# A change to a kernel

A Trainium2 kernel in Tile. Each change is traced through the code before it is run; then its result is given, and at the end why.

## The inputs

From the reference program:

~~~python
D_MODEL = 1024
BATCH = 1
SEQ = 1024
DEPTH = 1
GRID_W = 64
CTX_LEN = 256
MIX_W = D_MODEL
NA_HEADS = 8
NA_HEAD_DIM = 64
NA_W = NA_HEADS * NA_HEAD_DIM
NA_KH = 8
NA_KW = 16
SGU_GROUPS = 8
SGU_W = MIX_W - NA_W
SGU_GROUP_DIM = SGU_W // SGU_GROUPS
SGU_CHUNK = 128
IN_COLS = 3 * NA_W + 2 * SGU_W
N_GROUPS = 4
EXPERTS_PER_GROUP = 4
N_EXPERTS = N_GROUPS * EXPERTS_PER_GROUP
TOP_K = 2
D_EXPERT = D_MODEL // 2
N_MOD = 6
EPS = 1e-6
kernel_name = "hybrid_na_sgu_hmoe_dit"
_drawn_inputs = setup_inputs
def setup_inputs(seed: int = 0) -> dict:
    key = jax.random.key(seed)
    ks = jax.random.split(key, 22)
    def nrm(k, shape, s):
        return jax.random.normal(k, shape, jnp.float32) * s
    return {
        'x': nrm(ks[0], (BATCH, SEQ, D_MODEL), 1.0),
        'c': nrm(ks[1], (BATCH, D_MODEL), 1.0),
        'ctx': nrm(ks[2], (BATCH, CTX_LEN, D_MODEL), 1.0),
        'c_ctx': nrm(ks[3], (D_MODEL,), 1.0),
        'w_ada': nrm(ks[4], (DEPTH, D_MODEL, N_MOD * D_MODEL), 0.5 * D_MODEL ** -0.5),
        'b_ada': nrm(ks[5], (DEPTH, N_MOD * D_MODEL), 0.02),
        'w_in': nrm(ks[6], (DEPTH, D_MODEL, IN_COLS), D_MODEL ** -0.5),
        'q_gain': 1.0 + nrm(ks[7], (DEPTH, NA_HEAD_DIM), 0.02),
        'k_gain': 1.0 + nrm(ks[8], (DEPTH, NA_HEAD_DIM), 0.02),
        'rpb': nrm(ks[9], (DEPTH, NA_HEADS, 2 * NA_KH - 1, 2 * NA_KW - 1), 0.1),
        'sgu_ln': 1.0 + nrm(ks[10], (DEPTH, SGU_W), 0.02),
        'sgu_w': nrm(ks[11], (DEPTH, SGU_GROUPS, SGU_CHUNK, SGU_CHUNK), SGU_CHUNK ** -0.5),
        'sgu_b': 1.0 + nrm(ks[12], (DEPTH, SGU_GROUPS, SGU_CHUNK), 0.02),
        'out_gain': 1.0 + nrm(ks[13], (DEPTH, MIX_W), 0.02),
        'w_out': nrm(ks[14], (DEPTH, MIX_W, D_MODEL), MIX_W ** -0.5),
        'rg_w': nrm(ks[15], (DEPTH, D_MODEL, N_GROUPS), D_MODEL ** -0.5),
        'rg_b': nrm(ks[16], (DEPTH, N_GROUPS), 0.01),
        're_w': nrm(ks[17], (DEPTH, N_GROUPS, D_MODEL, EXPERTS_PER_GROUP), D_MODEL ** -0.5),
        're_b': nrm(ks[18], (DEPTH, N_GROUPS, EXPERTS_PER_GROUP), 0.01),
        'w1': nrm(ks[19], (DEPTH, N_EXPERTS, D_MODEL, D_EXPERT), D_MODEL ** -0.5),
        'w3': nrm(ks[20], (DEPTH, N_EXPERTS, D_MODEL, D_EXPERT), D_MODEL ** -0.5),
        'w2': nrm(ks[21], (DEPTH, N_EXPERTS, D_EXPERT, D_MODEL), D_EXPERT ** -0.5),
    }
def setup_inputs(seed=0):
    import zlib
    import numpy as np
    out = dict(_drawn_inputs(seed))
    spreads = {}
    factors = {'q_gain': 8.0,
     'k_gain': 8.0,
     'rpb': 8.0,
     'sgu_ln': 200.0,
     'sgu_b': 200.0,
     'out_gain': 53.275,
     'rg_b': 200.0,
     're_b': 200.0,
     'rg_w': 3.852,
     're_w': 4.886,
     'w1': 3.775,
     'w3': 3.497,
     'w2': 3.492}
    for name, (base, spread) in spreads.items():
        noise = np.random.default_rng([zlib.crc32(name.encode()), seed]).standard_normal(out[name].shape)
        drawn = base * np.exp(spread * noise) if base else spread * noise
        out[name] = __import__('jax').numpy.asarray(drawn.astype(out[name].dtype))
    for name, factor in factors.items():
        out[name] = (out[name] * factor).astype(out[name].dtype)
    return out
~~~

## The kernel

This version passes the check below. Parts that the changes do not touch are left out, as marked.

~~~python
import math
from contextlib import ExitStack
import numpy as np
import concourse.bass as bass
import concourse.tile as tile
from concourse import mybir
from concourse._compat import with_exitstack
from concourse.masks import make_identity
F32 = mybir.dt.float32
F32R = mybir.dt.float32r
BF16 = mybir.dt.bfloat16
I32 = mybir.dt.int32
AF = mybir.ActivationFunctionType
ALU = mybir.AluOpType
AX = mybir.AxisListType.X
PSUM = bass.MemoryType.PSUM
DRAM = bass.MemoryType.DRAM
P = 128
D = 1024
T = 1024
NT = T // P
NC = 256 // P
H = 8
KD = D // P
E = 16
EPS = 1e-6
NEG = -1e30
LK = 640
def _ap(src, offset, dims):
    return bass.AP(tensor=src.tensor, offset=src.offset + offset, ap=dims)
@with_exitstack
def hybrid_layer_kernel(ctx, tc, a, out):
    nc = tc.nc
    def pool(name, bufs=1, side="left", space=None):
        kw = dict(name=name, bufs=bufs)
        if space is not None:
            kw["space"] = space
            if space == PSUM:
                kw["reuse_waits"] = "tile"
        else:
            kw["side"] = side
            kw["reuse_waits"] = "tile"
        return tc.tile_pool(**kw)
    dram = ctx.enter_context(pool("dram", space=DRAM))
    vsD = dram.tile([T, 512], F32, name="vsD")
    mixD = dram.tile([T, 512], F32, name="mixD")
    vD = dram.tile([T, 512], F32, name="vD")
    qD = dram.tile([T, D], F32, name="qD")
    yD = dram.tile([T, D], F32, name="yD")
    hfD = dram.tile([T + P, D], F32, name="hfD")
    lD = [dram.tile([P * P, 2], I32, name=f"lD{i}") for i in range(2)]
    cst = ctx.enter_context(pool("cst"))
    ident = cst.tile([P, P], F32, name="ident")
    make_identity(nc, ident)
    nhalf = cst.tile([P, 8], F32, name="nhalf")
    nc.gpsimd.memset(nhalf, -0.5)
    sT = cst.tile([P, KD, 2], F32, name="sT")
    nc.sync.dma_start(sT, a["condT"])
    tri = cst.tile([P, P], BF16, name="tri")
    onesb = cst.tile([P, P], BF16, name="onesb")
    nc.gpsimd.memset(onesb, 1.0)
    onesf = cst.tile([P, P], F32, name="onesf")
    nc.gpsimd.memset(onesf, 1.0)
    nc.scalar.activation(sT, sT, AF.Silu)
    onesr = cst.tile([P, P], F32R, name="onesr")
    nc.scalar.activation(onesr, onesf, AF.Copy)
    def rsqrt(r, ss, scale, eps, n=1):
        nc.vector.tensor_scalar(r, ss, scale, eps, op0=ALU.mult, op1=ALU.add)
        nc.gpsimd.tensor_tensor(r, r, nhalf[:, :n], op=ALU.pow)
    def mm3(po, xh, xl, wh, wl, first, last):
        nc.tensor.matmul(po, xh, wh, start=first, stop=False)
        nc.tensor.matmul(po, xh, wl, start=False, stop=False)
        nc.tensor.matmul(po, xl, wh, start=False, stop=last)
# ... lines 74 to 81 left out
    acc2 = bcp.tile([P, 2, D], F32, name="acc2")
# ... lines 83 to 91 left out
    warm = pst.tile([P, 512], F32, tag="tr", name="warm")
    for _ in range(40):
        nc.tensor.matmul(warm[:, 0:P], onesb, onesb, start=True, stop=True)
    bA = wp.tile([2, 2 * D], F32, name="bA")
    bAr = []
    bm = wp.tile([2, 1], F32, name="bm")
    nc.gpsimd.iota(bm, pattern=[[0, 1]], base=0, channel_multiplier=-1, allow_small_or_imprecise_dtypes=True)
    sB = wp.tile([P, KD, P], F32, name="sB")
    for c in range(2):
        nc.vector.tensor_copy(sB[:, :, c * 64:(c + 1) * 64], sT[:, :, c:c + 1].to_broadcast([P, KD, 64]))
    sgb = cst.tile([P, H], F32, name="sgb")
    qg = cst.tile([P, 2], F32, name="qg")
    rw = cst.tile([P, KD, 20], F32, name="rw")
    rb = cst.tile([P, 20], F32, name="rb")
    kc = cst.tile([P, 36], F32, name="kc")
    gain = cst.tile([P, 1], F32, name="gain")
    trif = xp.tile([P, P], F32, name="trif")
    zero = xp.tile([P, 512], F32, name="zero")
    nc.gpsimd.memset(zero, 0.0)
    l0 = xp.tile([P, P, 2], I32, name="l0")
    nc.gpsimd.memset(l0, 0)
    l1 = zero.bitcast(I32)[:, 0:2 * P].rearrange("p (s c) -> p s c", c=2)
    pid = cst.tile([P, 1], I32, name="pid")
    nc.gpsimd.iota(pid, pattern=[[0, 1]], base=T, channel_multiplier=1)
    nc.gpsimd.tensor_copy(l0[:, :, 0], pid.to_broadcast([P, P]))
    def late_consts():
        nc.sync.dma_start(sgb, a["sgb"])
        nc.sync.dma_start(qg, a["qkg"])
        nc.sync.dma_start(rw, a["rw"].rearrange("(k p) n -> p k n", p=P))
        nc.sync.dma_start(rb, a["rb"])
        nc.sync.dma_start(kc, a["kc"])
        nc.sync.dma_start(trif, a["tri"])
        nc.gpsimd.tensor_copy(tri, trif)
    def zero_rows(i):
        if i < 2:
            for d in (hfD, out):
                nc.gpsimd.dma_start(d[T:T + P, i * 512:(i + 1) * 512], zero)
            nc.gpsimd.dma_start(lD[i].rearrange("(p s) c -> p s c", p=P), (l0, l1)[i])
        else:
            for h in range(2):
                nc.gpsimd.dma_start(hfD[(4 + i) * P:(5 + i) * P, h * 512:(h + 1) * 512], zero)
    GROUPS = [("v", 1024), ("k", 512), ("vs", 2048), ("q", 0), ("u", 1536)]
    raws = {}
    wsl = {}
    def w_load(g, k2):
        t = p1.tile([P, 2, 512], F32, tag="wraw", name="wraw", bufs=4)
        c0 = GROUPS[g][1]
        nc.sync.dma_start(t, a["w_in"][k2 * 256:(k2 + 1) * 256, c0:c0 + 512].rearrange("(k p) n -> p k n", p=P))
        raws[g, k2] = t
    def w_conv(g, k):
        if k % 2 == 0 and (g, k // 2) not in raws:
            w_load(g, k // 2)
        wsl[g, k] = w_split(raws[g, k // 2][:, k % 2, :])
    def w_split(r):
        hi = p1.tile([P, 512], F32R, tag="whi", name="whi", bufs=8)
        lo = p1.tile([P, 512], F32R, tag="wlo", name="wlo", bufs=8)
        nc.scalar.activation(hi, r, AF.Copy)
        nc.vector.tensor_tensor(lo, r, hi.bitcast(F32), op=ALU.subtract)
        return hi, lo
    xts = {}
    def x_load(t):
        xt = xp.tile([P, D], F32, tag="xt", name="xt", bufs=4)
        src = a["x"][t * P:(t + 1) * P, :] if t < NT else a["ctx"][(t - NT) * P:(t - NT + 1) * P, :]
        nc.sync.dma_start(xt, src)
        xts[t] = xt
    ada = [[xp.tile([P, D], F32, name=f"ada{c}{v}") for v in range(2)] for c in range(2)]
    hT = {t: tuple(hp.tile([P, KD, P], F32R, name=f"{n}{t}") for n in ("hhi", "hlo")) for t in range(NT)}
    sqs = {}
    def x_norm1(t):
        if t not in xts:
            x_load(t)
        junk = xp.tile([P, D], BF16, tag="junk", name="junk", bufs=1)
        ss = p1.tile([P, 1], F32, tag="ss", name="ss", bufs=4)
        nc.scalar.activation(junk, xts[t], AF.Square, accum_out=ss)
        rsqrt(ss, ss, 1.0 / D, EPS)
        sqs[t] = ss
    def x_norm2(t, part="ma", hf=None):
        xt = xts[t]
        c = 0 if t < NT else 1
        if "m" in part:
            nc.vector.scalar_tensor_tensor(xt, xt, sqs[t], ada[c][1], op0=ALU.mult, op1=ALU.mult)
        if "a" in part:
            sl = slice(0, D) if hf is None else slice(hf * 512, hf * 512 + 512)
            nc.vector.tensor_tensor(xt[:, sl], xt[:, sl], ada[c][0][:, sl], op=ALU.add)
    def x_T(t, halves=(0, 1)):
        xt = xts[t]
        if t not in hT:
            hT[t] = tuple(hcp[0].tile([P, KD, P], F32R, name=f"{n}{t}") for n in ("hhi", "hlo"))
        hi, lo = hT[t]
        for q in halves:
            tr = pst.tile([P, 4, P], F32, tag="tr", name="tr")
# ... lines 183 to 189 left out
    def ada_evac(c, v, hf, pa):
        sl = slice(c * 64, (c + 1) * 64)
        for o in range(2):
            nc.scalar.activation(ada[c][v][o * 64:(o + 1) * 64, hf * 512:hf * 512 + 512], pa[sl, :], AF.Identity,
                                 bias=onesf[sl, 0:1] if v else 0.0)
    blocks = ((1, 0), (1, 1), (0, 0), (0, 1))
    pas = []
    ada_w = {}
    def adaA_load(n):
        if n >= 16:
            return
        j, q = divmod(n, 4)
        v, hf = blocks[j]
        c0 = v * D + hf * 512
        wt = wp.tile([P, 2, 512], F32, tag="wada", name="wada", bufs=5)
        nc.sync.dma_start(wt, a["w_ada"][q * 256:(q + 1) * 256, c0:c0 + 512].rearrange("(k p) n -> p k n", p=P))
        ada_w[n] = wt
    def adaA_mm(n):
        j, q = divmod(n, 4)
        if q == 0:
            pas.append(pso.tile([P, 512], F32, tag="po", name="pa"))
        wt = ada_w.pop(n)
        for k in range(2):
            sk = q * 2 + k
            nc.tensor.matmul(pas[j], sB[:, sk, :], wt[:, k, :], start=sk == 0, stop=sk == KD - 1)
            if sk == 6:
                nc.tensor.matmul(pas[j], onesr[0:2, :], bAr[j], start=False, stop=False)
    def bias_split():
        for v, hf in blocks:
            b = bA[:, v * D + hf * 512:v * D + hf * 512 + 512]
            r = p1.tile([P, 512], F32R, tag="whi", name="bAr", bufs=8)[0:2, :]
            nc.scalar.activation(r, b, AF.Copy)
            nc.vector.scalar_tensor_tensor(r, r.bitcast(F32), bm, b, op0=ALU.mult, op1=ALU.add)
            bAr.append(r)
    MANUAL = {getattr(mybir.EngineType, n) for n in ("PE", "Activation", "DVE", "Pool", "SP")}
# ... lines 225 to 227 left out
    for n in range(5):
        adaA_load(n)
    side = {1: [bias_split, lambda: x_load(0)],
            4: [lambda: ada_evac(0, 1, 0, pas[0]), lambda: x_norm1(0)],
            5: [lambda: ada_evac(1, 1, 0, pas[0]), lambda: x_load(1)],
            8: [lambda: ada_evac(0, 1, 1, pas[1]), lambda: x_norm2(0, "m"), lambda: w_load(0, 0)],
            9: [lambda: ada_evac(1, 1, 1, pas[1]), lambda: x_norm1(1), lambda: w_load(0, 1)],
            10: [lambda: x_norm2(1, "m"), lambda: w_load(0, 2)],
            11: [lambda: w_load(0, 3), lambda: w_conv(0, 0), lambda: w_conv(0, 1)],
            12: [lambda: ada_evac(0, 0, 0, pas[2]), lambda: x_norm2(0, "a", 0), lambda: x_load(2)],
            13: [lambda: x_T(0, (0,)), lambda: x_norm2(1, "a", 0), lambda: w_conv(0, 2), lambda: w_conv(0, 3), lambda: x_load(3)],
            14: [lambda: w_conv(0, 4), lambda: x_T(1, (0,)), lambda: ada_evac(1, 0, 0, pas[2])],
            15: [late_consts]}
    for n in range(16):
# ... lines 242 to 263 left out
    def by_pos(d, t):
        aa, b = divmod(t, 4)
        return _ap(d, (b * 256 + aa * 4) * 512, [[8 * 512, 32], [512, 4], [1, 512]])
    def by_key(d, t):
        aa, b = divmod(t, 4)
        return _ap(d, (aa * 512 + b * 64) * 512, [[512, 64], [256 * 512, 2], [1, 512]])
    def post_vs(t, po):
        g = p1.tile([P, 512], F32, tag="wk", name="wk", bufs=4)
        nc.scalar.activation(g, po, AF.Gelu_apprx_tanh)
        st = p1.tile([P, 6], F32, tag="st", name="st", bufs=2)
        mv = p1.tile([P, 2], F32, tag="mv", name="mv", bufs=2)
        nc.vector.bn_stats(st, g)
        nc.vector.bn_aggr(mv, st)
        r = p1.tile([P, 1], F32, tag="ss", name="ss", bufs=4)
        rsqrt(r, mv[:, 1:2], 1.0, EPS)
        nc.vector.scalar_tensor_tensor(g, g, mv[:, 0:1], lng[0], op0=ALU.subtract, op1=ALU.mult)
        nc.vector.tensor_scalar(g, g, r, None, op0=ALU.mult)
        nc.gpsimd.dma_start(by_pos(vsD, t), g)
    def post_v(t, po):
        if t >= NT:
            nc.scalar.activation(Vc[:, t - NT, :], po, AF.Copy)
            return
        g = p1.tile([P, 512], F32, tag="wk", name="wk", bufs=4)
        nc.scalar.activation(g, po, AF.Copy)
        d = nc.gpsimd.dma_start(by_key(vD, t), g)
        if t >= 4:
            zero_rows(t - 4)
    def headnorm(po, then, dup=True):
        g = p1.tile([P, 512], F32, tag="wk", name="wk", bufs=4)
        ss = p1.tile([P, H], F32, tag="ss8", name="ss8", bufs=2)
# ... lines 294 to 296 left out
        def second():
            if dup:
                kn = knp[0].tile([P, H, 2, 64], F32, tag="kn", name="kn", bufs=1)
            else:
                kn = p1.tile([P, 512], F32, tag="wk", name="kq", bufs=4).rearrange("p (h s d) -> p h s d", h=H, s=1)
            nc.vector.tensor_tensor(kn[:, :, 0, :], po.rearrange("p (h d) -> p h d", h=H),
                                    ss[:, :, None].to_broadcast([P, H, 64]), op=ALU.mult)
            if dup:
                nc.vector.tensor_copy(kn[:, :, 1, :], kn[:, :, 0, :])
            return then(kn)
        return second
    def k_T(t, kn):
        for q in range(2):
            tr = pst.tile([P, 4, P], F32, tag="tr", name="tr")
            for i in range(4):
                nc.tensor.transpose(tr[:, i, :], kn[:, q * 4 + i, :, :], ident)
            if t < NT:
                aa, b = divmod(t, 4)
                dst = KS[:, q * 4:q * 4 + 4, 0:1024].rearrange("p h (g c) -> p h g c", g=4)[:, :, 2 * aa:2 * aa + 2, 64 * b:64 * b + 64]
                src = tr.rearrange("p h (c g) -> p h g c", g=2)
            else:
                c0 = 1024 + (t - NT) * P
                dst = KS[:, q * 4:q * 4 + 4, c0:c0 + P]
# ... lines 320 to 322 left out
    def post_k(t, po):
        return headnorm(po, lambda kn: (lambda: k_T(t, kn)))
    mixt = {}
    def mix_load(t):
        m = raw_slots[0][:, 512:1024] if t == NT - 1 else p1b[0].tile([P, 512], F32, tag="mx", name="mx", bufs=1)
        nc.sync.dma_start(m, by_pos(mixD, t))
        mixt[t] = m
    def sgu_norm(t, g):
        m = mixt.pop(t)
        nc.vector.tensor_tensor(g, g, m, op=ALU.mult)
        r = (p1 if t < NT - 1 else at0).tile([P, 1], F32, tag="ssu", name="ssu", bufs=2)
        nc.scalar.activation(m, g, AF.Square, accum_out=r)
        rsqrt(r, r, 1.0 / 512, EPS)
        def second():
            nc.vector.scalar_tensor_tensor(g, g, r, og[1], op0=ALU.mult, op1=ALU.mult)
            nc.sync.dma_start(yD[t * P:(t + 1) * P, 512:1024], g)
        return second
    def post_u(t, po):
        if t == NT - 1:
            return gelu_parts(t, po)
        g = p1.tile([P, 512], F32, tag="wk", name="wk", bufs=4)
        nc.scalar.activation(g, po, AF.Gelu_apprx_tanh)
        def first():
            f = sgu_norm(t, g)
            mix_load(t + 1)
            return f
        return first
    def gelu_parts(t, x):
        g = raw_slots[0][:, 0:512]
        def p1_():
            nc.scalar.activation(g, x, AF.Square)
            nc.vector.tensor_scalar(g, g, 0.044715, 1.0, op0=ALU.mult, op1=ALU.add)
        def p2_():
            nc.vector.tensor_tensor(g, g, x, op=ALU.mult)
            nc.scalar.activation(g, g, AF.Tanh, scale=math.sqrt(2.0 / math.pi))
        def p3_():
            nc.vector.scalar_tensor_tensor(g, g, 1.0, x, op0=ALU.add, op1=ALU.mult)
        def p4_():
            nc.vector.tensor_scalar(g, g, 0.5, None, op0=ALU.mult)
            tails.insert(0, sgu_norm(t, g))
        tails.extend([p1_, p2_, p3_, p4_])
    def post_q(t, po):
        def store(kn):
            eng = nc.sync if t < 5 else nc.gpsimd
            for i in range(2):
                eng.dma_start(qD[t * P:(t + 1) * P, :].rearrange("p (h s d) -> p h s d", h=H, s=2)[:, :, i, :], kn[:, :, 0, :])
        return headnorm(po, store, False)
# ... lines 370 to 373 left out
    def mix_start(f):
        if f == 0:
            mix["p"] = es_m.enter_context(pool("mixp", side="right"))
        sw = mix["p"].tile([P, 4, P], F32, name=f"sw{f}")
        va = mix["p"].tile([P, 8, 256], F32, name=f"va{f}")
        mix[f] = sw, va
        nc.sync.dma_start(sw, a["sgw"][4 * f:4 * f + 4].rearrange("h q p -> q h p"))
        nc.sync.dma_start(va, vsD.rearrange("(p n) c -> p n c", n=8)[:, :, f * 256:f * 256 + 256])
    def mix_run(f, h):
        sw, va = mix[f]
        po = pst.tile([P, 512], F32, tag="tr", name="po")
        nc.tensor.matmul(po, sw[:, h, :], va[:, :, h * 64:(h + 1) * 64], start=True, stop=True)
        nc.scalar.activation(va[:, :, h * 64:(h + 1) * 64], po.rearrange("p (n d) -> p n d", n=8), AF.Identity, bias=sgb[:, 4 * f + h:4 * f + h + 1])
        if h == 3:
            nc.sync.dma_start(mixD.rearrange("(p n) c -> p n c", n=8)[:, :, f * 256:f * 256 + 256], va)
            if f == 1:
                es_m.close()
    rowD = dram.tile([4, D], F32, name="rowD")
    ada_loads = [(v, k) for v in range(4) for k in range(KD)]
    ada_raw, splits, sums = [], [], []
    def ada_load():
        v, k = ada_loads.pop(0)
        if k == 0:
            nc.sync.dma_start(accs[v % 2], a["badaB"][v])
        t = p1.tile([P, 2, 512], F32, tag="wraw", name="wraw", bufs=4).rearrange("p a n -> p (a n)")
        nc.sync.dma_start(t, a["w_ada"][k * P:(k + 1) * P, (2 + v) * D:(3 + v) * D])
        ada_raw.append((v, k, t))
    def ada_acc():
        while ada_raw:
            v, k, t = ada_raw.pop(0)
            nc.vector.scalar_tensor_tensor(accs[v % 2], t, sT[:, k, 0:1], accs[v % 2], op0=ALU.mult, op1=ALU.add)
            if k == KD - 1:
                splits.append(v)
    def row_sum(v, i):
        x = accs[v % 2]
        sl = slice(i * 512, (i + 1) * 512)
        hl = p1.tile([P, 2, 512], F32, tag="wraw", name="wraw", bufs=4).bitcast(F32R)
# ... lines 411 to 413 left out
        def second():
            tr = pst.tile([P, 512], F32, tag="tr", name="tr")
            nc.tensor.matmul(tr, onesr, hi, start=True, stop=False)
            nc.tensor.matmul(tr, onesr, lo, start=False, stop=True)
            nc.scalar.activation(x[0:1, sl], tr[0:1, :], AF.Identity, bias=onesf[0:1, 0:1] if v == 2 else 0.0)
            if i == 1:
                nc.sync.dma_start(rowD[v:v + 1, :], x[0:1, :])
        return second
    def row_load(v, dst):
        nc.sync.dma_start(dst, _ap(rowD, v * D, [[0, P], [1, D]]))
    def win(t):
        aa, b = divmod(t, 4)
        return aa, min(max(2 * b - 1, 0), 4)
# ... lines 427 to 429 left out
    def q_load(t):
        nc.sync.dma_start(qd.rearrange("p h s d -> p (h s d)"), qD[t * P:(t + 1) * P, :])
    def b_load(t, hp2):
        aa, b = divmod(t, 4)
        s = aa * 3 + (0 if b == 0 else 2 if b == 3 else 1)
        bt = bts[hp2 % 2]
        nc.sync.dma_start(bt[:, :, 0:384], a["btab"][s, hp2])
        btl[t, hp2] = bt
    q12 = {}
    def q_T(t, q4):
        tr = psc.tile([P, 4, P], F32, tag="O", name="tr")
        for i in range(4):
            nc.tensor.transpose(tr[:, i, :], qd[:, q4 * 4 + i, :, :], ident)
        q1, q2 = q1s[q4], q2s[q4]
        nc.scalar.activation(q1, tr, AF.Identity, scale=gain)
        nc.vector.scalar_tensor_tensor(q2, tr, gain, q1.bitcast(F32), op0=ALU.mult, op1=ALU.subtract)
        q12[t, q4] = (q1, q2)
# ... lines 447 to 451 left out
    def s_mm1(t, h):
        q1, q2 = q12[t, h // 4]
        aa, cb0 = win(t)
        s = pss.tile([P, 1024], F32, tag="S", name="S")
        kw = KS[:, h, 0:1024].rearrange("p (g c) -> p g c", g=4)[:, aa:aa + 3, cb0 * 32:cb0 * 32 + 128]
        kx = KS[:, h, 1024:1280]
        nc.tensor.matmul(s[:, 128:512], q1[:, h % 4, :], kw, start=True, stop=False)
        nc.tensor.matmul(s[:, 128:512], q2[:, h % 4, :], kw, start=False, stop=True)
        nc.tensor.matmul(s[:, 512:768], q1[:, h % 4, :], kx, start=True, stop=False)
        nc.tensor.matmul(s[:, 512:768], q2[:, h % 4, :], kx, start=False, stop=True)
        Sps[t, h] = s[:, 128:768]
    def s_mm2(t, h):
        sv = Sps.pop((t, h))
        m = at0.tile([P, 1], F32, tag="m", name="m", bufs=4)
        nc.vector.tensor_tensor_reduce(sv, sv, btl[t, h // 2][:, h % 2, :], op0=ALU.add, op1=ALU.max, scale=1.0, scalar=-3e38, accum_out=m)
        nc.vector.tensor_scalar(m, m, -1.0, None, op0=ALU.mult)
        p = pts[(t * H + h) % 3]
        if h == 0 and t > 0:
            zs[t] = at.tile([P, H], F32, tag="z", name="z", bufs=2)
        nc.scalar.activation(p, sv, AF.Exp, bias=m, accum_out=zs[t][:, h:h + 1])
        Ps[t, h] = p
    def s_mm(t, h):
        s_mm1(t, h)
        s_mm2(t, h)
# ... lines 476 to 480 left out
    KS = None
# ... lines 482 to 484 left out
    Vc = vcp.tile([P, NC, 512], F32, name="Vc")
    for g, (nm, c0) in enumerate(GROUPS):
        tiles = list(range(NT))
# ... lines 488 to 493 left out
        if nm == "u":
            es_kn.close()
            at0 = es_a0.enter_context(pool("at0"))
            qd = at0.tile([P, H, 2, 64], F32, name="qd")
            q1s = [at0.tile([P, 4, P], F32R, name="q10")]
            q2s = [at0.tile([P, 4, P], F32R, name="q20")]
            bts = [at0.tile([P, 2, LK], F32, name=f"bt{i}") for i in range(2)]
            pts = [at0.tile([P, LK], F32, name=f"P{i}") for i in range(2)]
            zs[0] = at0.tile([P, H], F32, name="z0")
            raw_slots.append(at0.tile([P, D], F32, name="rawa0"))
# ... lines 504 to 506 left out
            og[1] = at0.tile([P, 512], F32, name="og1")
# ... lines 508 to 513 left out
        for it, t in enumerate(tiles):
# ... lines 515 to 520 left out
            if nm == "vs" and t == 0:
                lnp = es_l.enter_context(pool("lnp", side="right"))
                lng.append(lnp.tile([P, 512], F32, name="lng"))
# ... lines 524 to 543 left out
            po = psc.tile([P, 512], F32, tag="O", name="po") if (nm == "u" and last) or it % 3 == 2 else pso.tile([P, 512], F32, tag="po", name="po")
# ... lines 545 to 580 left out
        if g == 0:
            es_x.close()
            kvp = es_kv.enter_context(pool("kvp"))
            KS = kvp.tile([P, H, 1280], F32R, name="KS")
# ... lines 585 to 588 left out
    bc = accs + [gfp.tile([P, D], F32, name=f"bc{v}") for v in range(2)]
    hfp = ctx.enter_context(pool("hfp", side="right"))
    y0 = hfp.tile([P, D], F32, name="y0")
    yT = {0: [hfp.tile([P, KD, P], F32R, name=f"y{n}0") for n in ("hi", "lo")]}
    op = es_o.enter_context(pool("op", side="right"))
    woh = op.tile([P, KD, D], F32R, name="woh")
    wol = op.tile([P, KD, D], F32R, name="wol")
    def y_half(y, t, q, pl):
        hi, lo = yT[t]
        tr = pl.tile([P, 4, P], F32, tag="tr", name="tr")
        for i in range(4):
            k = q * 4 + i
            nc.tensor.transpose(tr[:, i, :], y[:, k * P:(k + 1) * P], ident)
        sl = slice(q * 4, q * 4 + 4)
        nc.scalar.activation(hi[:, sl, :], tr, AF.Copy)
        nc.vector.tensor_tensor(lo[:, sl, :], tr, hi[:, sl, :].bitcast(F32), op=ALU.subtract)
    es_a = ExitStack()
    at = es_a.enter_context(pool("at"))
    raw_slots.insert(0, at.tile([P, D], F32, name="rawa1"))
    og[0] = at.tile([P, 512], F32, name="og0")
    q1s.append(at.tile([P, 4, P], F32R, name="q11"))
    q2s.append(at.tile([P, 4, P], F32R, name="q21"))
    vt = [at.tile([P, 3, 512], F32, name=f"v{i}") for i in range(2)]
    pts.append(at.tile([P, LK], F32, name="P2"))
# ... lines 613 to 615 left out
    def raw_load(key, src):
        t = raw_slots[len(raw3) % 2]
        nc.sync.dma_start(t, src)
        raw3[key] = t
    def wo_conv(k, i):
        t = raw3[k][:, i * 512:(i + 1) * 512]
        h = woh[:, k, i * 512:(i + 1) * 512]
        nc.vector.tensor_copy(h, t)
        nc.vector.tensor_tensor(wol[:, k, i * 512:(i + 1) * 512], t, h.bitcast(F32), op=ALU.subtract)
    for k in range(KD):
        for i in range(2):
            loads.append((lambda k=k: raw_load(k, a["w_out"][k * P:(k + 1) * P, :])) if i == 0 else None)
            jobs.append(lambda k=k, i=i: wo_conv(k, i))
    AHEAD = 3
    def v_load(t):
        aa, cb0 = win(t)
        v = vt[t % 2]
        nc.sync.dma_start(v, _ap(vD, (aa * 256 + cb0 * 32) * 512, [[512, P], [256 * 512, 3], [1, 512]]))
        vws[t] = (v, aa, cb0)
    def p_T(t, h):
        p = Ps.pop((t, h))
        pt = at.tile([P, 5, P], F32, tag="PT", name="PT", bufs=2)
        ta = pst.tile([P, 4, P], F32, tag="tr", name="tr")
        for i in range(3):
            nc.tensor.transpose(ta[:, i, :], p[:, i * P:(i + 1) * P], ident)
        nc.scalar.activation(pt[:, 0:3, :], ta[:, 0:3, :], AF.Copy)
        tb = pst.tile([P, 4, P], F32, tag="tr", name="tr")
        for i in range(2):
            nc.tensor.transpose(tb[:, i, :], p[:, (3 + i) * P:(4 + i) * P], ident)
        PTs[t, h] = pt
        nc.scalar.activation(pt[:, 3:5, :], tb[:, 0:2, :], AF.Copy)
    def pv(t, h):
        pt = PTs.pop((t, h))
        if h == 0:
            Os[t] = psc.tile([P, 512], F32, tag="O", name="O")
        o = Os[t][:, h * 64:(h + 1) * 64]
        v = vws[t][0]
        for i in range(5):
            rhs = v[:, i, h * 64:(h + 1) * 64] if i < 3 else Vc[:, i - 3, h * 64:(h + 1) * 64]
            nc.tensor.matmul(o, pt[:, i, :], rhs, start=i == 0, stop=i == 4)
        if h == H - 1:
            z = zs[t]
            zi = at.tile([P, H], F32, tag="zi", name="zi", bufs=2)
            nc.vector.reciprocal(zi, z)
            y = at.tile([P, 512], F32, tag="y", name="y", bufs=2)
            nc.vector.tensor_tensor(y.rearrange("p (h d) -> p h d", h=H), Os[t].rearrange("p (h d) -> p h d", h=H),
                                    zi[:, :, None].to_broadcast([P, H, 64]), op=ALU.mult)
            r = at.tile([P, 1], F32, tag="r", name="r", bufs=2)
            def tail1():
                j = at.tile([P, 512], BF16, tag="j", name="j", bufs=1)
                nc.scalar.activation(j, y, AF.Square, accum_out=r)
                rsqrt(r, r, 1.0 / 512, EPS)
            def tail2():
                nc.vector.scalar_tensor_tensor(y, y, r, og[0], op0=ALU.mult, op1=ALU.mult)
                nc.gpsimd.dma_start(yD[t * P:(t + 1) * P, 0:512], y)
            tails.extend([tail1, tail2])
    steps = [(t, h) for t in range(NT) for h in range(H)]
    N = len(steps)
# ... lines 674 to 727 left out
    NS, NR = 6, 7
    CH = 6 * E
    rawp = ctx.enter_context(pool("rawp"))
    raw = [rawp.tile([P, 2048], F32, name=f"raw{i}") for i in range(3)]
    def slot_of(g):
        return g if g < 3 else g - 3 if g < 5 else g - 2 if g < 9 else slot_of(g - NR)
    sl0 = ctx.enter_context(pool("sl0"))
    chi = [sl0.tile([P, 2048], F32R, name=f"chi{i}") for i in range(2)]
    clo = [sl0.tile([P, 2048], F32R, name=f"clo{i}") for i in range(2)]
    held = []
    def e_load(g, eng=nc.sync):
        if g >= CH:
            return
        if held:
            held.append(g)
            return
        e, c = divmod(g, 6)
        r = raw[slot_of(g)]
        if c < 4:
            for i, w in enumerate(("w1", "w3")):
                eng.dma_start(r.rearrange("p (k n) -> p k n", k=4)[:, :, i * 256:(i + 1) * 256],
                                  a[w][e, (c % 2) * 512:(c % 2) * 512 + 512, (c // 2) * 256:(c // 2) * 256 + 256].rearrange("(k p) n -> p k n", p=P))
        else:
            eng.dma_start(r.rearrange("p (k n) -> p k n", k=2),
                              a["w2"][e, (c - 4) * 256:(c - 4) * 256 + 256, :].rearrange("(k p) n -> p k n", p=P))
    def e_conv(g, i, eng=None):
        if g >= CH:
            return
        e_hi(g, i)
        if eng is None:
            eng = nc.gpsimd if g >= 2 * 6 and i == 1 and g % 6 in (0, 5) else nc.vector
        e_lo(g, i, eng)
    def e_hi(g, i):
        sl = slice(i * 1024, (i + 1) * 1024)
        nc.scalar.activation(chi[g % NS][:, sl], raw[slot_of(g)][:, sl], AF.Copy)
    def e_lo(g, i, eng):
        sl = slice(i * 1024, (i + 1) * 1024)
        r, hi, lo = raw[slot_of(g)], chi[g % NS], clo[g % NS]
        eng.tensor_tensor(lo[:, sl], r[:, sl], hi[:, sl].bitcast(F32), op=ALU.subtract)
        if i == 1:
            e_load(g + NR if g > 1 else g + 3)
    es_r = ExitStack()
    rp = es_r.enter_context(pool("rp"))
# ... lines 771 to 776 left out
    iota = rp.tile([P, P], F32, name="iota")
    ioti = rp.tile([P, P], I32, name="ioti")
    nc.gpsimd.iota(ioti, pattern=[[1, P]], base=1, channel_multiplier=0)
    nc.gpsimd.tensor_copy(iota, ioti)
    def y_load(t):
        y = None
        if t:
            y = rp.tile([P, D], F32, tag="y", name="y", bufs=1)
            nc.sync.dma_start(y, yD[t * P:(t + 1) * P, :])
        x = rp.tile([P, D], F32, tag="x", name="x", bufs=2)
        nc.sync.dma_start(x, a["x"][t * P:(t + 1) * P, :])
        xs[t] = (y, x)
    def y_T(t):
        yT[t] = [rp.tile([P, KD, P], F32R, tag=n, name=n, bufs=2) for n in ("yhi", "ylo")]
        for q in range(2):
            y_half(xs[t][0], t, q, pst)
    def sm(shape, tag, dt=F32):
        return rp.tile(shape, dt, tag=tag, name=tag, bufs=2)
    def o_mm(t, c0, c1, hooks):
        hi, lo = yT[t]
        po = pso.tile([P, 512], F32, tag="po", name="po")[:, 0:c1 - c0]
        for k in range(KD):
            mm3(po, hi[:, k, :], lo[:, k, :], woh[:, k, c0:c1], wol[:, k, c0:c1], k == 0, k == KD - 1)
            for f in hooks.get(k, ()):
                f()
        return po
    def o_post(t, c0, c1, po):
        if c0 == 0:
            x1s[t] = (rp.tile([P, D], F32, tag="x1", name="x1", bufs=1), rp.tile([P, D], F32, tag="z", name="z", bufs=2),
# ... lines 806 to 810 left out
        nc.vector.tensor_tensor(z[:, sl], x1[:, sl], sc_f[:, sl], op=ALU.mult)
        i = c1 // 256 // (2 if t < NT - 1 else 1) - 1 - (t == NT - 1)
        junk = rp.tile([P, 512], BF16, tag="junk", name="junk", bufs=1)
        nc.scalar.activation(junk[:, 0:c1 - c0], x1[:, sl], AF.Square, accum_out=sq[:, i:i + 1])
# ... lines 815 to 817 left out
        if c1 == D:
            (nc.sync if t == NT - 1 else nc.gpsimd).dma_start(out[t * P:(t + 1) * P, :], x1)
    def o_norm(t):
        x1, z, sq, r = x1s[t]
        nc.vector.tensor_tensor(r, sq[:, 0:1], sq[:, 1:2], op=ALU.add)
        rsqrt(r, r, 1.0 / D, EPS)
    def hf_out(t):
        x1, z, sq, r = x1s[t]
        hf = hfs[t] = rp.tile([P, D], F32, tag="hf", name="hf", bufs=1)
        nc.vector.scalar_tensor_tensor(hf, z, r, sh_f, op0=ALU.mult, op1=ALU.add)
        nc.gpsimd.dma_start(hfD[t * P:(t + 1) * P, :], hf)
    def hf_pool(t):
        x1, z, sq, r = x1s[t]
        hf = hfs[t] = rp.tile([P, D], F32, tag="y" if t == NT - 1 else "hf", name="hf", bufs=1)
        nc.scalar.activation(hf, z, AF.Copy, scale=r)
        nc.gpsimd.tensor_tensor(hf, hf, sh_f, op=ALU.add)
        nc.sync.dma_start(hfD[t * P:(t + 1) * P, :], hf)
    def col_T(src, dst, q):
        tr = pst.tile([P, 4, P], F32, tag="tr", name="tr")
        for i in range(4):
            k = q * 4 + i
            nc.tensor.transpose(tr[:, i, :], src[:, k * P:(k + 1) * P], ident)
        nc.scalar.activation(dst[:, q * 4:q * 4 + 4, :], tr, AF.Copy)
    pls, sel0 = {}, {}
    def z_T(t, q):
        if q == 0:
            pls[t] = (rp.tile([P, KD, P], F32, tag="zT", name="zT", bufs=1), psr.tile([P, 32], F32, tag="pl", name="pl"))
        zT, pl = pls[t]
        col_T(x1s[t][1], zT, q)
    def z_mm(t, q):
        zT, pl = pls[t]
        for k in range(4 * q, 4 * q + 4):
            nc.tensor.matmul(pl[:, 0:20], zT[:, k, :], rw[:, k, :], start=k == 0, stop=k == KD - 1)
    rb2 = rp.tile([P, 20], F32, name="rb2")
    def shift_logits():
        shT = rp.tile([P, KD, P], F32, tag="zT", name="shT", bufs=1)
        pl = psr.tile([P, 32], F32, tag="pl", name="pl")
        for q in range(2):
            col_T(sh_f, shT, q)
        for k in range(KD):
            nc.tensor.matmul(pl[:, 0:20], shT[:, k, :], rw[:, k, :], start=k == 0, stop=k == KD - 1)
        nc.vector.tensor_tensor(rb2, pl[:, 0:20], rb, op=ALU.add)
    msum = rp.tile([P, E], BF16, name="msum")
    nc.gpsimd.memset(msum, 0.0)
    def first_max(v, tag):
        m = sm([P, 1], tag + "m")
        nc.vector.tensor_reduce(m, v, axis=AX, op=ALU.max)
        yield
        eq = sm([P, 4], tag + "e")
        nc.vector.scalar_tensor_tensor(eq, v, m, kc[:, 0:4], op0=ALU.is_equal, op1=ALU.mult)
        yield
        f = sm([P, 1], tag + "f")
        nc.vector.tensor_reduce(f, eq, axis=AX, op=ALU.max)
        yield
        nc.vector.tensor_scalar(eq, eq, f, None, op0=ALU.is_equal)
        return m, eq
    def route(t):
# ... lines 875 to 893 left out
        M = sm([P, 2, E], "M")
# ... lines 895 to 901 left out
        pr = psr.tile([P, 32], F32, tag="pr", name="pr")
# ... lines 903 to 927 left out
        yield
        with nc.allow_low_precision("whole numbers below 2048, exact in float32"):
            nc.vector.tensor_reduce(e8, sr, axis=AX, op=ALU.add)
        yield
        sr2 = sm([P, 2, E], "sr2")
        nc.vector.tensor_tensor(sr2, M, pr[:, None, 0:E].to_broadcast([P, 2, E]), op=ALU.mult)
        yield
        with nc.allow_low_precision("whole numbers below 2048, exact in float32"):
            nc.vector.tensor_reduce(rr, sr2, axis=AX, op=ALU.add)
        yield
# ... lines 938 to 943 left out
        slot = sm([P, 2], "slot", I32)
        nc.vector.scalar_tensor_tensor(slot, lo7, 128.0, rr, op0=ALU.mult, op1=ALU.add)
# ... lines 946 to 960 left out
    def upto(gen, mark=None, other=()):
        other = iter(other)
        for m in gen:
            if m is not None and m == mark:
                return
            next(other, None)
    y_load(0)
    y_load(1)
    for t in range(NT - 1):
# ... lines 970 to 972 left out
        if t == 0:
            h0[3] = [shift_logits]
        else:
            h0[2] = [lambda t=t: z_T(t - 1, 1)]
            h0[3] = [lambda t=t: z_mm(t - 1, 0)]
            h0[4] = [lambda t=t: z_mm(t - 1, 1)]
        o_post(t, 0, 512, o_mm(t, 0, 512, h0))
        if t >= 1:
# ... lines 981 to 983 left out
        if t >= 5:
            e_conv(t - 5, 0)
            e_conv(t - 5, 1)
        h1 = {1: [lambda t=t: y_T(t + 1)], 4: [lambda t=t: z_T(t, 0)]}
        if t >= 1:
            h1.setdefault(6, []).append(lambda: upto(rt))
        o_post(t, 512, D, o_mm(t, 512, D, h1))
        o_norm(t)
        if t + 2 < NT:
            y_load(t + 2)
    l0 = [cst.tile([P, 1, 2], I32, name=f"l0{i}") for i in range(2)]
# ... lines 995 to 1002 left out
    r6, r7 = route(t - 1), route(t)
    po0 = o_mm(t, 0, 512, {2: [lambda: z_T(t - 1, 1)], 4: [lambda: z_mm(t - 1, 0)], 5: [lambda: z_mm(t - 1, 1)]})
    hf_pool(t - 1)
    upto(r6, "mb")
    o_post(t, 0, 512, po0)
    o_post(t, 512, 768, o_mm(t, 512, 768, {}))
    po1 = o_mm(t, 768, D, {3: [lambda: upto(r6, "sel")], 6: [lambda: z_T(t, 0)]})
    es_o.close()
    ecr = ctx.enter_context(pool("ecr", side="right"))
    for i in range(2):
        raw.append(ecr.tile([P, 2048], F32, name=f"raw{3 + i}"))
    e_load(5)
    for i in range(2, 5):
        chi.append(ecr.tile([P, 2048], F32R, name=f"chi{i}"))
        clo.append(ecr.tile([P, 2048], F32R, name=f"clo{i}"))
    xg = [pst.tile([P, 4, P], F32, tag="tr", name="xg") for _ in range(2)]
    zl = pst.tile([P, 4, P], F32, tag="tr", name="zl")
    def z_last(i):
        zT, pl = pls[t]
        for k in range(2 * i, 2 * i + 2):
            nc.tensor.transpose(zl[:, k, :], x1s[t][1][:, (4 + k) * P:(5 + k) * P], ident)
        nc.scalar.activation(zT[:, 4 + 2 * i:6 + 2 * i, :], zl[:, 2 * i:2 * i + 2, :], AF.Copy)
    def z_last_mm(i):
        zT, pl = pls[t]
        for k in range(4 + 2 * i, 6 + 2 * i):
            nc.tensor.matmul(pl[:, 0:20], zT[:, k, :], rw[:, k, :], start=False, stop=k == KD - 1)
    def x_part(src, w, first, last, ks):
        for k in ks:
            nc.tensor.matmul(xg[k // 4][:, k % 4, :], src[:, k * P:(k + 1) * P], w, start=first and k % 4 == 0, stop=last and k % 4 == 3)
# ... lines 1032 to 1052 left out
    warm = pso.tile([P, 512], F32, tag="po", name="warm")
# ... lines 1054 to 1058 left out
    pcnt = pso.tile([P, 512], F32, tag="po", name="pcnt")
# ... lines 1060 to 1064 left out
    cnt = cst.tile([P, E], I32, name="cnt")
    nc.vector.tensor_copy(cnt, pcnt[:, 0:E])
    lt = cst.tile([P, E, 8, 2], I32, name="lt")
    lt2 = rp.tile([P, E * 8, 2], I32, name="lt2")
    ltv = lt.rearrange("p e j c -> p (e j) c")
    nc.sync.dma_start(ltv, lD[0].rearrange("(p s) c -> p s c", p=P))
    nc.sync.dma_start(lt2, lD[1].rearrange("(p s) c -> p s c", p=P))
    e_load(7)
    held.append(8)
    for i in range(4):
        e_lo(2 + i // 2, i % 2, nc.gpsimd if i == 3 else nc.vector)
    nc.gpsimd.tensor_tensor(ltv, ltv, lt2, op=ALU.add)
    es_ps.close()
    es_r.close()
    ep = ctx.enter_context(pool("ep"))
    psy = ctx.enter_context(pool("psy", bufs=4, space=PSUM))
    psh = ctx.enter_context(pool("psh", bufs=2, space=PSUM))
    pst = ctx.enter_context(pool("pst4", bufs=2, space=PSUM))
    raw.append(ep.tile([P, 2048], F32, name=f"raw{NR - 1}"))
    for i in range(5, NS):
        chi.append(ep.tile([P, 2048], F32R, name=f"chi{i}"))
        clo.append(ep.tile([P, 2048], F32R, name=f"clo{i}"))
    def wk(e, c, k):
        g = 6 * e + c
        n = 512 if c < 4 else 1024
        return chi[g % NS][:, k * n:(k + 1) * n], clo[g % NS][:, k * n:(k + 1) * n]
    xgs, xTs, hTs, hss, yss = {}, {}, {}, {}, {}
    def bank(j, first):
        if j:
            return psy.tile([P, 512], F32, tag="y", name="yb")
        return first.tile([P, 512], F32, tag="b", name="b")
    def bank4(j):
        return bank(j, pst).rearrange("p (a n) -> p a n", a=4)
    xgi, xTi = y0, yT[0]
    xTs[0, 0] = xTi
    xT0 = [ep.tile([P, KD, P], F32R, name=n) for n in ("xhi", "xlo")]
    xg2 = ep.tile([P, D], F32, name="xg2")
    def gather(e, j):
        xg = (sc_f, xgi, xg2)[min(j, 2)]
        nc.gpsimd.indirect_dma_start(out=xg, out_offset=None, in_=hfD[:, :],
                                     in_offset=bass.IndirectOffsetOnAxis(ap=lt[:, e, j, 0:1], axis=0))
        xgs[e, j] = xg
    def x_split(e, j):
        xg = xgs.pop((e, j))
        hi, lo = xTi if j == 0 else xT0
        for q in range(2):
            tr = bank4(j)
            for i in range(4):
                k = q * 4 + i
                nc.tensor.transpose(tr[:, i, :], xg[:, k * P:(k + 1) * P], ident)
            sl = slice(q * 4, q * 4 + 4)
            nc.scalar.activation(hi[:, sl, :], tr, AF.Copy)
            nc.vector.tensor_tensor(lo[:, sl, :], tr, hi[:, sl, :].bitcast(F32), op=ALU.subtract)
        xTs[e, j] = (hi, lo)
    def h_mm(e, j, f, hook=None):
        hi, lo = xTs[e, j]
        po = bank(j, psh)
        for k in range(KD):
            wh, wl = wk(e, 2 * f + k // 4, k % 4)
            mm3(po, hi[:, k, :], lo[:, k, :], wh, wl, k == 0, k == KD - 1)
            if hook is not None and k == hook[0]:
                hook[1]()
        s = "" if j == 0 else "i"
        h = ep.tile([P, 256], F32, tag="hs" + s, name="hs", bufs=1)
        nc.scalar.activation(h, po[:, 0:256], AF.Silu)
        nc.vector.tensor_tensor(h, h, po[:, 256:512], op=ALU.mult)
        hss[e, j, f] = h
    def h_T(e, j, f):
        s = "" if j == 0 else "i"
        if f == 0:
            hTs[e, j] = [ep.tile([P, 4, P], F32R, tag=n + s, name=n, bufs=1) for n in ("hhi", "hlo")]
        hi, lo = hTs[e, j]
        h = hss.pop((e, j, f))
        tr = bank4(j)
        for i in range(2):
            nc.tensor.transpose(tr[:, i, :], h[:, i * P:(i + 1) * P], ident)
        sl = slice(f * 2, f * 2 + 2)
        nc.scalar.activation(hi[:, sl, :], tr[:, 0:2, :], AF.Copy)
        nc.vector.tensor_tensor(lo[:, sl, :], tr[:, 0:2, :], hi[:, sl, :].bitcast(F32), op=ALU.subtract)
    def y_mm(e, j, k0, k1):
        hi, lo = hTs[e, j]
        if k0 == 0:
            yss[e, j] = [bank(1, psy) for _ in range(2)]
        for k in range(k0, k1):
            wh, wl = wk(e, 4 + k // 2, k % 2)
            for i in range(2):
                sl = slice(i * 512, (i + 1) * 512)
                mm3(yss[e, j][i], hi[:, k, :], lo[:, k, :], wh[:, sl], wl[:, sl], k == 0, k == 3)
    def y_out(e, j):
        s = "" if j == 0 else "i"
        y = ep.tile([P, D], F32, tag="ye" + s, name="ye", bufs=1)
        gate = lt[:, e, j, 1:2].bitcast(F32)
        for i in range(2):
            sl = slice(i * 512, (i + 1) * 512)
            nc.vector.scalar_tensor_tensor(y[:, sl], yss[e, j][i], gate, g_f[:, sl], op0=ALU.mult, op1=ALU.mult)
        nc.gpsimd.indirect_dma_start(out=out[:, :], out_offset=bass.IndirectOffsetOnAxis(ap=lt[:, e, j, 0:1], axis=0),
                                     in_=y, in_offset=None, compute_op=ALU.add)
    def more(e, j):
        with tc.If(cr[e] > P * j):
            if j > 1:
                x_split(e, j)
            if j + 1 < T // P:
                with tc.If(cr[e] > P * (j + 1)):
                    gather(e, j + 1)
            h_mm(e, j, 0)
            h_mm(e, j, 1, (2, lambda: h_T(e, j, 0)))
            y_mm(e, j, 0, 1)
            h_T(e, j, 1)
            y_mm(e, j, 1, 4)
            y_out(e, j)
            if j + 1 < T // P:
                more(e, j + 1)
    def conv2(g):
        for i in range(2):
            e_conv(g, i)
    cr = {}
    def count(e):
        if e < E:
            cr[e] = nc.values_load(cnt[0:1, e:e + 1], min_val=0, max_val=T)
    def gather_more(e):
        if e < E:
            with tc.If(cr[e] > P):
                gather(e, 1)
    es_ms.close()
    count(0)
    gather_more(0)
    es_ms = ExitStack()
    es_ms.enter_context(tc.manual_schedule(engines=MANUAL))
    gather(1, 0)
    for g in [held.pop(0) for _ in held[:]]:
        e_load(g, nc.gpsimd)
    h_mm(0, 0, 0)
    conv2(4)
    h_mm(0, 0, 1, (2, lambda: h_T(0, 0, 0)))
    conv2(5)
    with tc.If(cr[0] > P):
        x_split(0, 1)
    h_T(0, 0, 1)
    for e in range(E):
        g0 = 6 * e
        count(e + 1)
        if e == 0:
            y_mm(0, 0, 0, 4)
            y_out(0, 0)
            more(0, 1)
            gather_more(1)
            x_split(1, 0)
            gather(2, 0)
            conv2(6)
            conv2(7)
            conv2(8)
            conv2(9)
            continue
        with tc.If(cr[e] > P):
            x_split(e, 1)
        h_mm(e, 0, 0)
        gather_more(e + 1)
        conv2(g0 + 4)
        conv2(g0 + 5)
        more(e, 1)
        def b_hook():
            h_T(e, 0, 0)
            conv2(g0 + 6)
        h_mm(e, 0, 1, (2, b_hook))
        if e + 1 < E:
            x_split(e + 1, 0)
        if e + 2 < E:
            gather(e + 2, 0)
        y_mm(e, 0, 0, 1)
        h_T(e, 0, 1)
        conv2(g0 + 7)
        y_mm(e, 0, 1, 4)
        conv2(g0 + 8)
        y_out(e, 0)
        conv2(g0 + 9)
    es_ms.close()
def _place(p):
    c2, r1, c8, r4, r2 = p // 64, p // 32 % 2, p // 4 % 8, p // 2 % 2, p % 2
    return 4 * r2 + 2 * r4 + r1, 8 * c2 + c8
def _perm():
    p = []
    for aa in range(2):
        for b in range(4):
            for i in range(P):
                r, c = _place(i)
                p.append((8 * aa + r) * 64 + 16 * b + c)
    return np.array(p)
def _bias_index():
    idx = np.full((6, P, 384, 2), -1, np.int64)
    for aa in range(2):
        for bi, b in enumerate((0, 1, 3)):
            cb0 = min(max(2 * b - 1, 0), 4)
            for p in range(P):
                r, c = _place(p)
                r, c = 8 * aa + r, 16 * b + c
                rs, cs = min(max(r - 4, 0), 8), min(max(c - 8, 0), 48)
                for n in range(384):
                    kr = 4 * (aa + n // 128) + 2 * (n % 2) + n // 16 % 2
# ... lines 1263 to 1266 left out
def _layouts(x, c, ctx, c_ctx, w_ada, b_ada, w_in, q_gain, k_gain, rpb, sgu_ln, sgu_w, sgu_b,
             out_gain, w_out, rg_w, rg_b, re_w, re_b, w1, w3, w2):
    f = lambda v: np.asarray(v)
    d = {}
    d["x"] = f(x)[0][_perm()]
# ... lines 1272 to 1278 left out
    d["qkg"] = np.stack([np.tile(f(q_gain)[0], 2), np.tile(f(k_gain)[0], 2)], axis=-1)
# ... lines 1280 to 1301 left out
def kernel(**inputs):
# ... lines 1303 to 1306 left out
    aps = {n: nc.dram_tensor("in_" + n, v.shape, mybir.dt.from_np(v.dtype), kind="ExternalInput").ap() for n, v in arrays.items()}
    out = nc.dram_tensor("out_0", (T + P, D), F32, kind="ExternalOutput").ap()
    with tile.TileContext(nc) as tc:
        hybrid_layer_kernel(tc, aps, out)
    r = _run(nc, [{"in_" + n: v for n, v in arrays.items()}], core_ids=[0])
# ... lines 1312 to 1316 left out
~~~

## The check

Each version is built for the chip and then run in the instruction-level simulator with its race detector on. The run must end, and the outputs must be finite and agree with the reference within bounds. A version can fail by a data race, a semaphore race, a deadlock, NaN or inf, wrong values, a read of memory that it has not written, or a refusal by the build. The simulator fills memory that was never written with NaN and refuses most reads of bytes that still belong to an earlier tile. Tile gives a tile its slot at its first write; tiles of one tag take their slots in the order in which the code first writes them, while other ready work may be reordered; a deadlock over slots is found when the kernel is built.

## Change 1, to the kernel above

~~~diff
--- before.py
+++ after.py
@@ -1116,6 +1116,7 @@
             nc.scalar.activation(hi[:, sl, :], tr, AF.Copy)
             nc.vector.tensor_tensor(lo[:, sl, :], tr, hi[:, sl, :].bitcast(F32), op=ALU.subtract)
         xTs[e, j] = (hi, lo)
+    hi1 = ep.tile([P, 256], F32, name="hi1")
     def h_mm(e, j, f, hook=None):
         hi, lo = xTs[e, j]
         po = bank(j, psh)
@@ -1124,8 +1125,7 @@
             mm3(po, hi[:, k, :], lo[:, k, :], wh, wl, k == 0, k == KD - 1)
             if hook is not None and k == hook[0]:
                 hook[1]()
-        s = "" if j == 0 else "i"
-        h = ep.tile([P, 256], F32, tag="hs" + s, name="hs", bufs=1)
+        h = hi1 if j else ep.tile([P, 256], F32, tag="hs", name="hs", bufs=1)
         nc.scalar.activation(h, po[:, 0:256], AF.Silu)
         nc.vector.tensor_tensor(h, h, po[:, 256:512], op=ALU.mult)
         hss[e, j, f] = h
@@ -1159,20 +1159,24 @@
             nc.vector.scalar_tensor_tensor(y[:, sl], yss[e, j][i], gate, g_f[:, sl], op0=ALU.mult, op1=ALU.mult)
         nc.gpsimd.indirect_dma_start(out=out[:, :], out_offset=bass.IndirectOffsetOnAxis(ap=lt[:, e, j, 0:1], axis=0),
                                      in_=y, in_offset=None, compute_op=ALU.add)
+    def gather_next(e, j):
+        if j < T // P:
+            with tc.If(cr[e] > P * j):
+                gather(e, j)
+    def rest(e, j):
+        h_mm(e, j, 1, (2, lambda: h_T(e, j, 0)))
+        y_mm(e, j, 0, 1)
+        h_T(e, j, 1)
+        y_mm(e, j, 1, 4)
+        y_out(e, j)
     def more(e, j):
-        with tc.If(cr[e] > P * j):
-            if j > 1:
-                x_split(e, j)
-            if j + 1 < T // P:
-                with tc.If(cr[e] > P * (j + 1)):
-                    gather(e, j + 1)
-            h_mm(e, j, 0)
-            h_mm(e, j, 1, (2, lambda: h_T(e, j, 0)))
-            y_mm(e, j, 0, 1)
-            h_T(e, j, 1)
-            y_mm(e, j, 1, 4)
-            y_out(e, j)
-            if j + 1 < T // P:
+        if j < T // P:
+            with tc.If(cr[e] > P * j):
+                if j > 1:
+                    x_split(e, j)
+                gather_next(e, j + 1)
+                h_mm(e, j, 0)
+                rest(e, j)
                 more(e, j + 1)
     def conv2(g):
         for i in range(2):
@@ -1183,20 +1187,21 @@
             cr[e] = nc.values_load(cnt[0:1, e:e + 1], min_val=0, max_val=T)
     def gather_more(e):
         if e < E:
-            with tc.If(cr[e] > P):
-                gather(e, 1)
+            gather_next(e, 1)
     es_ms.close()
     count(0)
     gather_more(0)
     es_ms = ExitStack()
     es_ms.enter_context(tc.manual_schedule(engines=MANUAL))
     gather(1, 0)
+    gather_next(0, 2)
     for g in [held.pop(0) for _ in held[:]]:
         e_load(g, nc.gpsimd)
     h_mm(0, 0, 0)
     conv2(4)
     h_mm(0, 0, 1, (2, lambda: h_T(0, 0, 0)))
     conv2(5)
+    more(0, 2)
     with tc.If(cr[0] > P):
         x_split(0, 1)
     h_T(0, 0, 1)
@@ -1206,12 +1211,15 @@
         if e == 0:
             y_mm(0, 0, 0, 4)
             y_out(0, 0)
-            more(0, 1)
             gather_more(1)
+            with tc.If(cr[0] > P):
+                h_mm(0, 1, 0)
+            conv2(6)
+            conv2(7)
+            with tc.If(cr[0] > P):
+                rest(0, 1)
             x_split(1, 0)
             gather(2, 0)
-            conv2(6)
-            conv2(7)
             conv2(8)
             conv2(9)
             continue
~~~

### Trace

1. The diff, in order.
- `hi1 = ep.tile([P, 256], F32, name="hi1")`: a new fixed SBUF tile in `ep`, 1 KiB per partition.
- `h_mm`: for j>0, `h` becomes `hi1` instead of a fresh tile of tag "hsi". For j=0, tag "hs" stays.
- `gather_next`, `rest`: pieces of the old `more`. `more` now tests `j < T // P` itself.
- `gather_more`: calls `gather_next(e, 1)`.
- Before the held loads: `gather_next(0, 2)`, which writes `xg2`.
- After `conv2(5)`: `more(0, 2)`, which touches `xg2`, `xT0`, `hi1`, psy banks, tags "hhii", "hloi" and "yei", and `out`.
- Expert 0: `more(0, 1)` is removed. `h_mm(0, 1, 0)` and `rest(0, 1)` run in separate `If`s with `conv2(6)` and `conv2(7)` between them, and `gather_more(1)` runs before both.

2. Space and operands. Tag "hsi" had one [P,256] F32 slot of 1024 B, and its only user was the replaced line. `hi1` is also 1024 B, so the total is unchanged. ScalarE writes `hi1` from PSUM, VectorE multiplies it by one PSUM operand, and PE reads it in the transposes. These are the same engines, memories and dtypes as before.

3. `hi1` within one block. Does the second half overwrite the first before it is transposed?
- `h_mm(e, j, 0)` writes `hi1` with Silu and the multiply.
- `rest` calls `h_mm(e, j, 1, (2, ...h_T(e, j, 0)))`. The hook at k=2 transposes `hi1`. Only after k=7 does `nc.scalar.activation(h, po[:, 0:256], AF.Silu)` write it again.
- `h_T(e, j, 1)` follows that write.
The code order is write, read, write, read, all on one tracked tile, so Tile makes the Silu wait for the transposes. The order is right.

4. `hi1` across the two `If`s of expert 0. The first `If(cr[0] > P)` writes it and the second reads it under the same register value, so both are taken or neither is. Between them lie `conv2(6)` and `conv2(7)`, which touch only `raw`, `chi` and `clo`. `more(0, 2)` also uses `hi1`, but it ends before `h_mm(0, 1, 0)` in code. The dictionary entry `hss[0, 1, 0]` survives until the hook in `rest` pops it. A tile written in one `If` and read in a later one also occurs with `xT0`, from `x_split(e, 1)` to `more(e, 1)`. Tile, by its dependency tracking, carries the waits on a named tile. The read finds written bytes.

5. Weight slots, with NS=6. `wk(e, c, k)` takes `chi[(6e+c) % 6]`.
- `h_mm(0, 1, 0)`: f=0, c = 0 and 1, slots 0 and 1.
- `conv2(6)` writes slot 0 and `conv2(7)` slot 1, both after that call.
- `rest(0, 1)`: f=1 reads c = 2 and 3, and `y_mm` reads c = 4 and 5. These are slots 2 to 5.
- `conv2(8)` writes slot 2 and `conv2(9)` slot 3, after `rest` and after `x_split(1, 0)`.
Does anything after `conv2(6)` still want slots 0 or 1 for expert 0? The blocks j≥2 would, but `more(0, 2)` has moved ahead of the loop. `rest(0, 1)` does not call `more`. No reader is left behind.

6. Weights for `more(0, 2)`. It needs slots 0 to 5 holding expert 0. Slots 0 to 3 feed `h_mm(0, 0, 0)` and `h_mm(0, 0, 1)` before it. Slots 4 and 5 are filled by `conv2(4)` and `conv2(5)`, both ahead of `more(0, 2)`. Later `y_mm(0, 0, 0, 4)` reads slots 4 and 5 again. If the `If` is not taken, PE must still wait there. The loop for e≥1 has the same shape (`conv2(g0 + 4)`, `conv2(g0 + 5)`, `more(e, 1)`, then the unconditional `y_mm`), and the `If` is scheduled as a unit.

7. Raw loads. `conv2(g)` ends by issuing `e_load(g + NR)` when g>1, so 4 gives 11, 5 gives 12, 6 gives 13 and 7 gives 14. The order 4, 5, 6, 7, 8, 9 is unchanged, and so is each raw slot's order of read then reload. `gather_next(0, 2)` only goes ahead of the held loads on Pool, and its sources `hfD` and `lt` precede it.

8. Gather buffers. `gather(e, j)` uses `sc_f`, `xgi` or `xg2` by `min(j, 2)`.
- `gather(0, 1)` writes `xgi` before the manual part, `gather(1, 0)` writes `sc_f`, and `gather_next(0, 2)` writes `xg2`.
- `more(0, 2)`: `x_split(0, 2)` pops key (0,2), set by that gather under the same test `cr[0] > 256`. Then `gather_next(0, 3)` rewrites `xg2`, after its transposes in code.
- Middle trip j=4: `x_split(0, 4)` consumes what j=3 gathered, then j=5 is gathered.
- Last trip j=7: `gather_next(0, 8)` and `more(0, 8)` both stop at `j < T // P`, where T // P = 8.
- `x_split(0, 1)` pops (0,1) from `xgi`, untouched since its gather. `gather_more(1)` overwrites `xgi` only afterwards, and `count(1)` set `cr[1]` at the loop's head.
Every key and buffer has its writer first.

9. `xT0`. Blocks 2 to 7 write and read it inside `more(0, 2)`. `x_split(0, 1)` then writes block 1, which `h_mm(0, 1, 0)` and `h_mm(0, 1, 1)` read. Does anything write it between those two? `gather_more(1)` touches `xgi` and the conversions touch weights. `x_split(1, 0)` comes after `rest` and writes `xTi`, since j=0. The two halves read the same block.

10. Work of j=0 left open across `more(0, 2)`. `hss[0, 0, 1]` sits in tag "hs", and `hTs[0, 0]` in "hhi" and "hlo". Blocks j≥2 use `hi1`, "hhii", "hloi" and "yei". A shared one-slot tag would have deadlocked here, and none is shared. `xTi` is also free of writers until `x_split(1, 0)`.

11. PSUM banks. psy has 4 slots of tag "y". At `more(0, 2)` no psy tile is pending: j=0 uses psh and pst4. Within a block, transposes and `h_mm` take one bank each and are evacuated. `y_mm` takes two, and the `h_T(e, j, 1)` between its parts takes one more, at most three unreleased. `y_mm(0, 0)` takes two, freed by `y_out(0, 0)` before `h_mm(0, 1, 0)`. In the split, `po` of `h_mm(0, 1, 0)` is read by Silu and the multiply inside its own `If`, so no psy bank spans the conversions. Two live tiles share no bank, and each accumulation group starts with `first`. The `h_T` hook writes another bank. No cycle over slots appears.

12. Accumulating into `out`. The order is now blocks 2 and up, then 0, then 1. The Trainium skill's DMA page warns that an accumulate beside another access of the same bytes loses writes unless the earlier semaphore is awaited. All these DMAs name `out[:, :]`, so Tile sees write after write and waits in code order, as between `more(e, 1)` and `y_out(e, 0)` for later experts. Fp32 addition is only reordered. Whether token rows repeat within one list is settled in `route`, which is partly left out and unchanged.

13. Deadlock by order. With the listed engines scheduled manually, each follows code order, and every read in the new order has its writer earlier in code. Waits therefore point backwards. The `If`s test `cr[0]`, already loaded by `count(0)`, and nesting under `more(0, 2)` is one level shallower than under the old `more(0, 1)`.

14. Weighing. No step leaves a fault. The riskiest new access is the read of slots 0 and 1 by `h_mm(0, 1, 0)` against `conv2(6)` and `conv2(7)`. It is closed because `rest(0, 1)` begins with `h_mm(e, j, 1, ...)`, which reads slots 2 and 3, while j≥2 was finished by `more(0, 2)`. The next riskiest is `hi1` across two `If`s, closed by the equal conditions and the absence of a writer between. The forecast is a pass, with some doubt left about how the builder treats the dependencies between the new conditional blocks.

Verdict before the run: it passes the check (chance of passing: 87 in 100).

### Result

The version passed the check.

## Why change 1 passed

A near version deadlocked:

~~~text
DeadlockException: Deadlock detected!
Tile hs_7198 (needed by I-7199, InstActivation from kernel.py::1129) is waiting for a slot of tag 'hsi' of pool 'ep' (bufs=1); all of that tag's slots are held by hs_7150.
If the tiles on a line above must be live at the same time, raise bufs= for their tag or give some of them another tag.
  line 1317, in kernel: with tile.TileContext(nc) as tc:
~~~

From that version to this one:

~~~diff
--- before.py
+++ after.py
@@ -1117,4 +1117,5 @@
             nc.vector.tensor_tensor(lo[:, sl, :], tr, hi[:, sl, :].bitcast(F32), op=ALU.subtract)
         xTs[e, j] = (hi, lo)
+    hi1 = ep.tile([P, 256], F32, name="hi1")
     def h_mm(e, j, f, hook=None):
         hi, lo = xTs[e, j]
@@ -1125,6 +1126,5 @@
             if hook is not None and k == hook[0]:
                 hook[1]()
-        s = "" if j == 0 else "i"
-        h = ep.tile([P, 256], F32, tag="hs" + s, name="hs", bufs=1)
+        h = hi1 if j else ep.tile([P, 256], F32, tag="hs", name="hs", bufs=1)
         nc.scalar.activation(h, po[:, 0:256], AF.Silu)
         nc.vector.tensor_tensor(h, h, po[:, 256:512], op=ALU.mult)
~~~

The change splits expert 0's second block over two conditionals: `h_mm(0, 1, 0)` sits in one `with tc.If(cr[0] > P):` and `rest(0, 1)` in another, with conversions between. The first half is written in the first `If`, and the hook in `rest` transposes it in the second. That same `If` then writes the next half.

In the near version each half was a new tile of tag `"hs" + s` with `bufs=1`. The message says that hs_7198, needed by the InstActivation I-7199, waits for a slot of tag 'hsi' held by hs_7150. Likely these are the halves f=1 and f=0 of expert 0's second block. A likely mechanism is that a tile born outside an `If`, which is scheduled as a unit, gives back its slot only after that `If`, while the new tile needs the slot inside it. The message shows the held slot, not this reason.

`h = hi1 if j else ...` with the fixed `hi1` needs no second slot. What remains is tracked ordering: transposes, then the next Silu. Before the change both halves stood in one `If` of `more`, and that version passed with the one-slot tag. The rule that one slot serves one live tile comes from the message.

On a chip. No chip run of this version is shown, and a pass in the simulator leaves that open.

The trace in hindsight. The forecast was right. Steps 3 and 4 decide it: write, transpose, rewrite of one `hi1`, and both conditionals testing `cr[0] > P`. 

One gap remains: step 13's argument that waits "point backwards" covers reads and writers only and would also have cleared the near version. Slot release across two conditionals is what `hi1` avoids; step 10 came near it with "A shared one-slot tag would have deadlocked", but for other tiles. Step 14 ranked `hi1` second.

Recounted: 1024 B, slots 0 to 5, loads 11 to 14 and three psy banks of four hold. Step 12 left repeated rows to `route`, and steps 4 and 12 assumed Tile's ordering across conditionals; the pass is consistent with both, but nothing printed shows which of the conditionals the run took.

To carry over. When a change splits one conditional block into two, look for each one-slot tag whose tile is first written in the first block and whose next tile is first written in the second. A fixed tile avoids that slot wait, provided its reads still precede its rewrite.
